# A change to a kernel

A Trainium2 kernel in Tile for eight cores. Each change is traced through the code before it is run; then its result is given, and at the end why.

## The inputs

From the reference program:

~~~python
D_MODEL = 1024
BATCH = 1
SEQ = 2048
DEPTH = 1
D_MIX = D_MODEL
D_CONV = D_MIX // 2
CONV_GROUPS = 8
CONV_GROUP_DIM = D_CONV // CONV_GROUPS
CONV_K_MIX = 3
DN_HEADS = 4
DN_HEAD_DIM = (D_MIX - D_CONV) // DN_HEADS
DN_QK = DN_HEADS * DN_HEAD_DIM
DN_V = DN_HEADS * DN_HEAD_DIM
CONV_K_QKV = 4
CHUNK = 64
FFN_HIDDEN = ((8 * D_MODEL // 3 + 255) // 256) * 256
N_MOD = 6
EPS = 1e-6
P_IN = 3 * D_CONV + 2 * DN_QK + 2 * DN_V + 2 * DN_HEADS
kernel_name = 'hybrid_conv_deltanet_adaln_layer'
_drawn_inputs = setup_float32
def setup_float32(seed: int = 0) -> dict:
    key = jax.random.key(0)
    ks = jax.random.split(key, 20)
    f32 = jnp.float32
    L, D = DEPTH, D_MODEL
    def normal(k, shape, scale):
        return jax.random.normal(k, shape, f32) * scale
    dt = jnp.exp(jax.random.uniform(ks[12], (L, DN_HEADS), f32) * (math.log(0.1) - math.log(0.001)) + math.log(0.001))
    return {
        'x': normal(ks[0], (BATCH, SEQ, D), 1.0),
        'c': normal(ks[1], (BATCH, D), 1.0),
        'w_ada': normal(ks[2], (L, D, N_MOD * D), 0.5 * D ** -0.5),
        'b_ada': normal(ks[3], (L, N_MOD * D), 0.02),
        'w_ada_final': normal(ks[4], (D, 2 * D), 0.5 * D ** -0.5),
        'b_ada_final': normal(ks[5], (2 * D,), 0.02),
        'g_norm_mix': 1.0 + normal(ks[6], (L, D), 0.1),
        'g_norm_ffn': 1.0 + normal(ks[7], (L, D), 0.1),
        'g_norm_final': 1.0 + normal(ks[8], (D,), 0.1),
        'w_in': normal(ks[9], (L, D, P_IN), D ** -0.5),
        'conv_w_mix': normal(ks[10], (L, CONV_K_MIX, D_CONV), CONV_K_MIX ** -0.5),
        'conv_w_qkv': normal(ks[11], (L, CONV_K_QKV, 2 * DN_QK + DN_V), CONV_K_QKV ** -0.5),
        'a_log': jnp.log(jax.random.uniform(ks[13], (L, DN_HEADS), f32, minval=1.0, maxval=16.0)),
        'dt_bias': dt + jnp.log(-jnp.expm1(-dt)),
        'g_conv_out': 1.0 + normal(ks[14], (L, D_CONV), 0.1),
        'g_dn_out': 1.0 + normal(ks[15], (L, DN_HEAD_DIM), 0.1),
        'w_out': normal(ks[16], (L, D_MIX, D), D_MIX ** -0.5),
        'w_gate_up': normal(ks[17], (L, D, 2 * FFN_HIDDEN), D ** -0.5),
        'w_down': normal(ks[18], (L, FFN_HIDDEN, D), FFN_HIDDEN ** -0.5),
    }
def setup_float32(seed=0):
    import zlib
    import numpy as np
    out = dict(_drawn_inputs(seed))
    spreads = {}
    factors = {'a_log': 11.51,
     'g_conv_out': 3.069,
     'g_dn_out': 4.508,
     'g_norm_ffn': 2.769,
     'dt_bias': 2.739}
    for name, (base, spread) in spreads.items():
        noise = np.random.default_rng([zlib.crc32(name.encode()), seed]).standard_normal(out[name].shape)
        drawn = base * np.exp(spread * noise) if base else spread * noise
        out[name] = jnp.asarray(drawn.astype(out[name].dtype))
    for name, factor in factors.items():
        out[name] = (out[name] * factor).astype(out[name].dtype)
    return out
def setup_inputs():
    return {k: jnp.asarray(v).astype(jnp.bfloat16) for k, v in setup_float32(0).items()}
~~~

## The kernel

This version passes the check below. Parts that the changes do not touch are left out, as marked.

~~~python
import concourse.bass as bass
import concourse.tile as tile
from concourse import mybir
from concourse.replica_groups import get_cc_xor_peer_info
BF = mybir.dt.bfloat16
F32 = mybir.dt.float32
ACT = mybir.ActivationFunctionType
ALU = mybir.AluOpType
GROUPS = [list(range(8))]
P = 128
D = 1024
TOK = 256
HB = 260
EPS = 1e-6
NHID = 22
LNEXP = "natural_log_exp_and_others"
SILU = "silu_and_others"
EXP = "exp_and_others"
def input_shard_spec():
    return {}
def kernel(tc, ins, outs):
    nc = tc.nc
    cst_cm = tc.tile_pool(name="cst", bufs=1)
    wp_cm = tc.tile_pool(name="wp", bufs=8)
    ps_cm = tc.psum_pool(name="ps", bufs=2)
    with cst_cm as cst, wp_cm as wp, ps_cm as ps, tc.manual_schedule():
        body(tc, nc, ins, outs, cst, wp, ps)
def body(tc, nc, ins, outs, cst, wp, ps):
# ... lines 29 to 31 left out
    sub, act_, vec, pool, pe = nc.sync, nc.scalar, nc.vector, nc.gpsimd, nc.tensor
    def bank(tag, nm="bk"):
        return ps.tile([P, 512], F32, tag=tag, bufs={"pp": 2, "pd": 4, "po": 2}[tag], name=nm)
    wide = [False, 0]
    def pproj():
        wide[1] += 1
        return bank("po" if wide[0] and wide[1] % 2 else "pp", "pp")
    def pd():
        return bank("pd", "pd")
    def po():
        return bank("po", "po")
    def pt(tag="pd"):
        return ps.tile([P, 1024], BF, tag=tag, bufs={"pp": 2, "pd": 4}[tag], name="pt")
    def mm(o, l, r, start, stop):
        return pe.matmul(o, lhsT=l, rhs=r, start=start, stop=stop)
    def after(inst, dep):
        tc.add_manual_dep(
            inst.ins,
            dep.ins.name,
            mybir.DependencyInfo(mybir.DependencyClass.Sync, mybir.DependencyReason.DATA),
            reason="keep the DMA queues short ahead of an exchange",
        )
    streams = []
    def fill(n=1):
        while n > 0 and streams:
            try:
                next(streams[0])
                n -= 1
            except StopIteration:
                streams.pop(0)
    def finish(gen):
        if gen in streams:
            streams.remove(gen)
            for _ in gen:
                pass
    def add(gen):
        streams.append(gen)
        return gen
    e1_cm = tc.tile_pool(name="e1", bufs=1)
    e1 = e1_cm.__enter__()
    c_rows = cst.tile([8, P], BF, name="c_rows")
# ... lines 73 to 75 left out
    xs = cst.tile([P, 2, D], BF, name="xs")
    xv = x[0, bass.ds(pid * 256, 256), :].rearrange("(t p) d -> p t d", p=P)
    wa = wp.tile([P, 8, 256], BF, tag="wc", name="wa")
    sub.dma_start(out=wa[:], in_=wada[:, bass.ds(pid * 256, 256)].rearrange("(k p) c -> p k c", p=P))
    sub.dma_start(out=xs[:, 0, :], in_=xv[:, 0, :])
    act_.preload_act_table_set(LNEXP)
    xh = e1.tile([4, D], BF, tag="lr", name="xh")
    sub.dma_start(out=xh[:], in_=x[0, bass.ds((pid * 256 + 2044) % 2048, 4), :])
    sub.dma_start(out=xs[:, 1, :], in_=xv[:, 1, :])
    bA = e1.tile([1, 256], BF, name="bA")
    sub.dma_start(out=bA[:], in_=ins["b_ada"][0:1, bass.ds(pid * 256, 256)])
    prm = e1.tile([56, P], BF, name="prm")
    prm2 = e1.tile([25, P], BF, name="prm2")
    sub.dma_start(out=prm[48:56, :], in_=ins["g_norm_mix"][0].rearrange("(f p) -> f p", p=P))
    sub.dma_start(out=prm[0:48, :], in_=ins["conv_w_qkv"][0].rearrange("j (f p) -> (j f) p", p=P))
    def wtile(nm, pool_=None):
        return (pool_ or wp).tile([P, 8, 512], BF, tag="wc", name=nm)
    def wload(t, src, lo=0, hi=512):
        return sub.dma_start(out=t[:, :, lo:hi], in_=src[:, lo:hi].rearrange("(k p) c -> p k c", p=P))
    wk = wtile("wk")
    wload(wk, w_in[0, :, 2048:2560], 0, 256)
    alog = e1.tile([P, 4], BF, name="alog")
    dtb = e1.tile([P, 4], BF, name="dtb")
    wab = e1.tile([P, 8, 8], BF, name="wab")
# ... lines 100 to 102 left out
    ones_b = e1.tile([P, P], BF, name="ones_b")
    pool.memset(ones_b[:], 1.0)
    ident = cst.tile([P, P], BF, name="ident")
    pool.affine_select(out=ident[:], in_=ones_b[:], pattern=[[-1, P]], compare_op=ALU.is_equal, fill=0.0, base=0, channel_multiplier=1)
    zer = e1.tile([P, 512], BF, name="zer")
    vec.memset(zer[:], 0.0)
    eps_t = cst.tile([P, 1], F32, name="eps_t")
    pool.memset(eps_t[:], EPS)
    eps2_t = cst.tile([P, 1], F32, name="eps2_t")
    pool.memset(eps2_t[:], EPS * EPS * P)
    nhalf = cst.tile([P, 8], F32, name="nhalf")
    pool.memset(nhalf[:], -0.5)
    grp = e1.tile([P, P], BF, name="grp")
    pool.memset(grp[:], 0.0)
    pool.memset(grp[0:64, 0:64], 1.0 / 64)
    pool.memset(grp[64:128, 64:128], 1.0 / 64)
    m_incl = e1.tile([P, P], BF, name="m_incl")
    pool.affine_select(out=m_incl[:], in_=ones_b[:], pattern=[[1, P]], compare_op=ALU.is_ge, fill=0.0, base=0, channel_multiplier=-1)
    m_gt = e1.tile([P, P], BF, name="m_gt")
    pool.affine_select(out=m_gt[:], in_=ones_b[:], pattern=[[-1, P]], compare_op=ALU.is_gt, fill=0.0, base=0, channel_multiplier=1)
    m_strict = e1.tile([P, P], BF, name="m_strict")
    pool.tensor_tensor(out=m_strict[:], in0=m_incl[:], in1=ident[:], op=ALU.subtract)
    flagtab = e1.tile([P, 8], F32, name="flagtab")
    pool.memset(flagtab[:], 1.0)
    pool.memset(flagtab[:, 0:1], 0.0)
    def keep_warm(n):
        wps = po()
        for _ in range(n):
            mm(wps[:], ident[:], zer[:], True, True)
    gA = e1.tile([P, 8, 2], F32, name="gA")
# ... lines 133 to 136 left out
    cse = e1.tile([P, 8], F32, name="cse")
    act_.activation(cse[:], tp[:, 0:8], ACT.Exp, scale=-1.0)
    vec.tensor_scalar(out=cse[:], in0=cse[:], scalar1=1.0, scalar2=None, op0=ALU.add)
    vec.reciprocal(out=cse[:], in_=cse[:])
    act_cols = e1.tile([P, 8], BF, name="act_cols")
    vec.tensor_tensor(out=act_cols[:], in0=cse[:], in1=tp[:, 0:8], op=ALU.mult)
    flag = e1.tile([P, 1], F32, name="flag")
    vec.tensor_copy(out=flag[:], in_=flagtab[:, bass.ds(pid, 1)])
# ... lines 145 to 150 left out
    colA = e1.tile([P, 2], F32, name="colA")
    xss = [e1.tile([P, 1], F32, name=f"xss{t}") for t in range(2)]
    xr = [e1.tile([P, 1], F32, name=f"xr{t}") for t in range(2)]
    junk = cst.tile([P, D], BF, name="junk")
    xn = e1.tile([P, 2, D], BF, tag="xnwu", name="xn")
    xT = e1.tile([P, 8, TOK], BF, tag="gb", name="xT")
    cols = e1.tile([P, 56], F32, name="cols")
    colsb = e1.tile([P, 56], BF, name="colsb")
    cols2 = cst.tile([P, 25], F32, name="cols2")
    def x_norm(t):
        act_.activation(junk[:], xs[:, t, :], ACT.Square, accum_out=xss[t][:])
        act_.activation(xr[t][:], xss[t][:], ACT.Ln, scale=1.0 / D, bias=eps_t[:])
        act_.activation(xr[t][:], xr[t][:], ACT.Exp, scale=-0.5)
    def x_scale(t):
        vec.tensor_scalar(out=xn[:, t, :], in0=xs[:, t, :], scalar1=xr[t][:], scalar2=None, op0=ALU.mult)
    def x_transpose(t):
        for half in range(2):
            tp = pt()
            for k in range(4):
                pe.transpose(tp[:, k * P : (k + 1) * P], xn[:, t, (half * 4 + k) * P : (half * 4 + k + 1) * P], ident[:])
            o_ = xT[:, half * 4 : half * 4 + 4, t * P : (t + 1) * P]
            tv = tp[:, 0:512].rearrange("p (k n) -> p k n", n=P)
            if half == 0:
                vec.tensor_copy(out=o_, in_=tv)
            else:
                act_.copy(out=o_, in_=tv)
    x_norm(0)
    hx = pt("pp")
    for k in range(8):
        pe.transpose(hx[:, k * 4 : (k + 1) * 4], xh[:, k * P : (k + 1) * P], ident[0:4, 0:4])
    xhs = e1.tile([P, 8, 4], BF, name="xhs")
    xhq = e1.tile([P, 8, 4], BF, name="xhq")
    rh = e1.tile([P, 4], F32, name="rh")
    vec.tensor_copy(out=colA[:], in_=pr[:, 0:2])
# ... lines 185 to 188 left out
    vec.tensor_copy(out=xhs[:], in_=hx[:, 0:32].rearrange("p (k n) -> p k n", n=4))
    vec.tensor_tensor(out=xhq[:], in0=xhs[:], in1=xhs[:], op=ALU.mult)
# ... lines 191 to 200 left out
    colsk = e1.tile([P, 48], BF, name="colsk")
    vec.tensor_copy(out=cols[:], in_=tpc[:, 0:56])
    vec.tensor_copy(out=colsb[:], in_=tpc[:, 0:56])
    vec.tensor_scalar(out=colsk[:], in0=tpc[:, 0:48], scalar1=0.5, scalar2=None, op0=ALU.mult)
# ... lines 205 to 207 left out
    xhn = e1.tile([P, 8, 4], F32, name="xhn")
    vec.tensor_tensor(out=xhn[:], in0=xhs[:], in1=rh[:].unsqueeze(1).to_broadcast([P, 8, 4]), op=ALU.mult)
    keep_warm(5)
    nA = e1.tile([P, 4], F32, name="nA")
    act_.activation(nA[:], alog[:], ACT.Exp)
    G1 = e1.tile([P, 8], F32, name="G1")
    S1 = gA[:, 0:4, :].rearrange("p r j -> p (r j)")
    vec.scalar_tensor_tensor(out=G1[:], in0=gA[:, 4:8, :].rearrange("p r j -> p (r j)"), scalar=1.0, in1=cols[:, 48:56], op0=ALU.add, op1=ALU.mult)
    hT = e1.tile([P, 8, HB], BF, name="hT")
# ... lines 217 to 221 left out
    hh = e1.tile([P, 8, 4], F32, name="hh")
    vec.scalar_tensor_tensor(out=hh[:], in0=xhn[:], scalar=flag[:], in1=G1[:].unsqueeze(2).to_broadcast([P, 8, 4]), op0=ALU.mult, op1=ALU.mult)
    vec.scalar_tensor_tensor(out=hT[:, :, 0:4], in0=S1.unsqueeze(2).to_broadcast([P, 8, 4]), scalar=flag[:], in1=hh[:], op0=ALU.mult, op1=ALU.add)
    diag = e1.tile([P, 12, 4, P], BF, tag="big", name="diag")
    dmix = e1.tile([P, 3, P], BF, name="dmix")
    qcols = colsb[:, 0:48].rearrange("p (j f) -> p f j", f=12)
    kcols = colsk[:].rearrange("p (j f) -> p f j", f=12)
    def mkdiag(f, eng):
        eng.tensor_tensor(out=diag[:, f], in0=ident[:].unsqueeze(1).to_broadcast([P, 4, P]), in1=(kcols if 4 <= f < 8 else qcols)[:, f, :].unsqueeze(2).to_broadcast([P, 4, P]), op=ALU.mult)
    ident4 = e1.tile([P, 4, P], BF, name="ident4")
    pool.tensor_copy(out=ident4[:], in_=ident[:].unsqueeze(1).to_broadcast([P, 4, P]))
    for f in (4, 5, 6, 7):
        mkdiag(f, pool)
    def fh(ap, i, half=0):
        b = 1 << i
        return ap.rearrange("p (n w) -> p n w", w=2 * b)[:, :, half * b : (half + 1) * b]
    def fh4(ap, i, half=0):
        b = 1 << i
        return ap.rearrange("p h (n w) -> p h n w", w=2 * b)[:, :, :, half * b : (half + 1) * b]
    blkt = e1.tile([P, P], BF, name="blkt")
    blk = [ident[:]]
    off = 0
    for i in range(6):
# ... lines 245 to 247 left out
        src = blk[-1].rearrange("p (n w) -> p n w", w=2)
        pool.tensor_tensor(out=dst, in0=src[:, :, 0], in1=src[:, :, 1], op=ALU.add)
        blk.append(dst)
    TU = [e1.tile([P, 2, 4, P], BF, name=f"TU{t}") for t in range(2)]
    U = [TU[t][:, 1] for t in range(2)]
    Xt = [[TU[t][:, 0]] + [e1.tile([P, 4, P], BF, tag=f"x{t}_{i}", name=f"X{t}_{i}")[:] for i in range(1, 7)] for t in range(2)]
    for t in range(2):
        for a in range(2):
            pool.tensor_copy(out=TU[t][:, a], in_=ident4[:])
    for i in range(1, 7):
        for t in range(2):
            pool.tensor_copy(out=Xt[t][i], in_=ident4[:])
    after(wload(wk, w_in[0, :, 2048:2560], 256, 512), sentA)
    sub.dma_start(out=prm2[0:12, :], in_=ins["conv_w_mix"][0].rearrange("j (f p) -> (j f) p", p=P))
# ... lines 262 to 268 left out
    wb1 = wp.tile([P, 8, 256], BF, tag="wc", name="wb1")
    sub.dma_start(out=wb1[:], in_=ins["w_ada_final"][:, bass.ds(pid * 256, 256)].rearrange("(k p) c -> p k c", p=P))
    bB = e1.tile([1, 768], BF, name="bB")
    sub.dma_start(out=bB[:, 0:512], in_=ins["b_ada"][0:1, bass.ds(pid * 512 + 2048, 512)])
    sub.dma_start(out=bB[:, 512:768], in_=ins["b_ada_final"][:].unsqueeze(0)[:, bass.ds(pid * 256, 256)])
    wq = wtile("wq")
    wload(wq, w_in[0, :, 1536:2048])
# ... lines 276 to 283 left out
    gfin = cst.tile([P, D], BF, name="gfin")
    sub.dma_start(out=gfin[:], in_=ins["g_norm_final"][:].partition_broadcast(P))
    wo = []
    for n in range(2):
        wo.append(wtile(f"wo{n}"))
        wload(wo[n], ins["w_out"][0, :, n * 512 : (n + 1) * 512])
    pab = pd()
    for t in range(2):
# ... lines 292 to 294 left out
    asb = e1.tile([P, 2, 4], F32, name="asb")
    vec.tensor_tensor(out=asb[:], in0=abv[:, :, 0:4], in1=dtb[:].unsqueeze(1).to_broadcast([P, 2, 4]), op=ALU.add)
    nab = e1.tile([P, 2, 4], F32, name="nab")
    vec.scalar_tensor_tensor(out=nab[:], in0=asb[:], scalar=-1.0, in1=asb[:], op0=ALU.mult, op1=ALU.min)
    beta = e1.tile([P, 2, 4], F32, name="beta")
    act_.activation(beta[:], abv[:, :, 4:8], ACT.Exp, scale=-1.0)
    act_.activation(nab[:], nab[:], ACT.Exp)
    up1 = e1.tile([P, 2, 4], F32, name="up1")
    um1 = e1.tile([P, 2, 4], F32, name="um1")
    lnu = e1.tile([P, 2, 4], F32, name="lnu")
    tiny = e1.tile([P, 2, 4], F32, name="tiny")
    vec.tensor_scalar(out=up1[:], in0=nab[:], scalar1=1.0, scalar2=None, op0=ALU.add)
    act_.activation(lnu[:], up1[:], ACT.Ln)
    act_.preload_act_table_set(EXP)
    vec.tensor_scalar(out=um1[:], in0=up1[:], scalar1=-1.0, scalar2=None, op0=ALU.add)
    vec.scalar_tensor_tensor(out=tiny[:], in0=um1[:], scalar=0.0, in1=nab[:], op0=ALU.is_equal, op1=ALU.mult)
    vec.tensor_scalar(out=um1[:], in0=um1[:], scalar1=1e-30, scalar2=None, op0=ALU.max)
    vec.reciprocal(out=um1[:], in_=um1[:])
    vec.tensor_tensor(out=um1[:], in0=um1[:], in1=nab[:], op=ALU.mult)
    vec.tensor_tensor(out=um1[:], in0=um1[:], in1=lnu[:], op=ALU.mult)
    vec.tensor_tensor(out=nab[:], in0=um1[:], in1=tiny[:], op=ALU.add)
    sp = e1.tile([P, 2, 4], F32, name="sp")
    vec.scalar_tensor_tensor(out=sp[:], in0=asb[:], scalar=0.0, in1=nab[:], op0=ALU.max, op1=ALU.add)
    g = e1.tile([P, 2, 4], F32, name="g")
    vec.scalar_tensor_tensor(out=g[:], in0=sp[:], scalar=-1.0, in1=nA[:].unsqueeze(1).to_broadcast([P, 2, 4]), op0=ALU.mult, op1=ALU.mult)
    gall = e1.tile([P, 2, 8], BF, name="gall")
    gf = g[:].rearrange("p t h -> p (t h)")
    vec.tensor_copy(out=gall[:, 0, :], in_=gf)
    vec.tensor_tensor(out=gall[:, 1, :], in0=gf, in1=gall[:, 0, :], op=ALU.subtract)
    def proj_units(wt, f, evac, lo=0, bk=pproj):
        pp = bk()
        for k in range(8):
            mm(pp[:, 0 : HB - lo], wt[:, k, f * P : (f + 1) * P], hT[:, k, lo:HB], k == 0, k == 7)
            if k == 3:
                yield
        evac(pp)
        yield
    def qkv_proj(wt, nm):
        raw = e1.tile([P, 4, HB], BF, tag="raw", bufs=2, name=nm + "_raw")
        def gen(f):
            def ev(pp):
                if nm != "k" or f < 3:
                    act_.copy(out=raw[:, f, :], in_=pp[:, 0:HB])
                else:
                    vec.tensor_copy(out=raw[:, f, :], in_=pp[:, 0:HB])
            return proj_units(wt, f, ev, bk=po if nm == "k" and f > 1 else pproj)
        return raw, gen
    def qkv_conv(raw, base, o, halved=False):
        for f2 in range(2):
            pc = pproj()
            for fi in range(2):
# ... lines 346 to 348 left out
                if fi == 0:
                    yield
            ov_, pv_ = o[:, f2 * 2 : f2 * 2 + 2, :], pc[:].rearrange("p (f n) -> p f n", n=TOK)
            if halved:
                th = e1.tile([P, 2, TOK], F32, tag=("lr", "xnwu")[f2], name="th")
                act_.activation(th[:], pv_, ACT.Tanh)
                vec.scalar_tensor_tensor(out=ov_, in0=th[:], scalar=1.0, in1=pv_, op0=ALU.add, op1=ALU.mult)
            else:
                act_.activation(ov_, pv_, ACT.Silu)
            yield
    def run(gen):
        for _ in gen:
            pass
    kraw, kgen = qkv_proj(wk, "k")
    kT = e1.tile([P, 4, TOK], BF, name="kT")
    vT = e1.tile([P, 4, TOK], BF, name="vT")
    qT = e1.tile([P, 4, TOK], BF, name="qT")
    run(kgen(0))
    run(kgen(1))
    ed_s = e1.tile([P, 2, 4, P], BF, name="ed_s")
    ed_i = e1.tile([P, 2, 4, P], BF, name="ed_i")
    egrow = e1.tile([P, 2, 4, P], BF, name="egrow")
    def mkrD(t):
        rD = e1.tile([P, 2, 4, P], BF, tag="rD", bufs=2, name=f"rD{t}")
        for hl in range(2):
            vec.tensor_tensor(out=rD[:, hl], in0=m_incl[:].unsqueeze(1).to_broadcast([P, 4, P]), in1=gall[:, hl, t * 4 : t * 4 + 4].unsqueeze(2).to_broadcast([P, 4, P]), op=ALU.mult)
        return rD
    def decay_mm(t, rD):
        pD = pd()
        pG = pd()
        for hl in range(2):
            mm(pD[:], m_gt[:], rD[:, hl].rearrange("p h c -> p (h c)"), hl == 0, hl == 1)
        for hl in range(2):
            mm(pG[:], ones_b[:], rD[:, hl].rearrange("p h c -> p (h c)"), hl == 0, hl == 1)
        act_.activation(ed_i[:, t].rearrange("p h c -> p (h c)"), pD[:], ACT.Exp)
        act_.activation(egrow[:, t].rearrange("p h c -> p (h c)"), pG[:], ACT.Exp)
        vec.tensor_tensor(out=ed_s[:, t], in0=ed_i[:, t], in1=m_strict[:].unsqueeze(1).to_broadcast([P, 4, P]), op=ALU.mult)
    rD0 = mkrD(0)
    run(kgen(2))
    rD1 = mkrD(1)
    run(kgen(3))
    pg = pd()
    for a, mat in enumerate((m_incl, m_gt, ones_b)):
        for hl in range(2):
            mm(pg[:, a * 8 : a * 8 + 8], mat[:], gall[:, hl, :], hl == 0, hl == 1)
    ex = e1.tile([P, 24], F32, name="ex")
    act_.activation(ex[:], pg[:, 0:24], ACT.Exp)
    decay_mm(0, rD0)
    ksq = e1.tile([P, 4, TOK], BF, tag="sq", name="ksq")
    def ksquare(f2):
        sl = kT[:, f2 * 2 : f2 * 2 + 2, :]
        vec.tensor_tensor(out=ksq[:, f2 * 2 : f2 * 2 + 2, :], in0=sl, in1=sl, op=ALU.mult)
    kc = qkv_conv(kraw, 4, kT, halved=True)
    next(kc)
    next(kc)
    ksquare(0)
    decay_mm(1, rD1)
    run(kc)
    ksquare(1)
    act_.preload_act_table_set(SILU)
    vec.tensor_scalar(out=beta[:], in0=beta[:], scalar1=1.0, scalar2=None, op0=ALU.add)
    vec.reciprocal(out=beta[:], in_=beta[:])
    vraw, vgen = qkv_proj(wv, "v")
    run(vgen(0))
    v1 = vgen(1)
    next(v1)
    def sumsq_mm(sq):
        pq = pd()
        for t in range(2):
            for h in range(4):
                i = t * 4 + h
                mm(pq[:, i : i + 1], sq[:, h, t * P : (t + 1) * P], ones_b[:, 0:1], True, True)
        return pq
    pkk = []
    for t in range(2):
# ... lines 424 to 427 left out
        pkk.append(p_)
    run(v1)
    pk = sumsq_mm(ksq)
    ktp = []
# ... lines 432 to 436 left out
    ssk = e1.tile([P, 8], F32, name="ssk")
    rk2 = e1.tile([P, 8], F32, name="rk2")
    mv = e1.tile([P, 2, 4], F32, name="mv")
    rk = e1.tile([P, 2, 4], F32, name="rk")
    nk = e1.tile([P, 2, 4], F32, name="nk")
    av = e1.tile([P, 2, 4], F32, name="av")
    kd = e1.tile([P, 2, 4], F32, name="kd")
    def f8(ap):
        return ap.rearrange("p t h -> p (t h)")
    exI = e1.tile([P, 2, 4, P], BF, name="exI")
    for t in range(2):
        pool.tensor_tensor(out=exI[:, t], in0=ident4[:], in1=ex[:, 16 + t * 4 : 20 + t * 4].unsqueeze(2).to_broadcast([P, 4, P]), op=ALU.mult)
    vec.tensor_scalar(out=ssk[:], in0=pk[:, 0:8], scalar1=EPS, scalar2=None, op0=ALU.add)
    vec.reciprocal(out=rk2[:], in_=ssk[:])
    vec.scalar_tensor_tensor(out=f8(mv[:]), in0=rk2[:], scalar=-1.0, in1=f8(beta[:]), op0=ALU.mult, op1=ALU.mult)
    pool.tensor_tensor(out=f8(rk[:]), in0=ssk[:], in1=nhalf[:], op=ALU.pow)
    for f in (8, 9, 10, 11):
        mkdiag(f, pool)
    M = e1.tile([P, 2, 4, P], BF, tag="M", name="M")
    for t in range(2):
        for h in range(4):
            vec.scalar_tensor_tensor(out=M[:, t, h, :], in0=pkk[t][:, h * P : (h + 1) * P], scalar=mv[:, t, h : h + 1], in1=ed_s[:, t, h, :], op0=ALU.mult, op1=ALU.mult)
    XR = e1.tile([P, 2, 4, 2 * P], BF, name="XR")
    kdec = e1.tile([P, 2, 4, P], BF, name="kdec")
    ktok = e1.tile([P, 2, 4, P], BF, name="ktok")
    for t in range(2):
        act_.copy(out=ktok[:, t].rearrange("p h c -> p (h c)"), in_=ktp[t][:, 0:512])
    run(vgen(2))
    run(vgen(3))
    exn = e1.tile([P, 8], F32, name="exn")
    vec.tensor_scalar(out=exn[:], in0=ex[:, 0:8], scalar1=-1.0, scalar2=None, op0=ALU.mult)
    def gen_v():
        yield from qkv_conv(vraw, 8, vT)
    gB = cst.tile([P, 8, 6], F32, name="gB")
    rows = {}
    colB = e1.tile([P, 6], F32, name="colB")
    def gen_vtok():
        tp = pt("pp")
        pe.transpose(tp[:, 0:25], prm2[:], ident[0:25, 0:25])
        vec.tensor_copy(out=cols2[:], in_=tp[:, 0:25])
        for j in range(3):
            pool.tensor_scalar(out=dmix[:, j, :], in0=ident[:], scalar1=cols2[:, j * 4 + 3 : j * 4 + 4], scalar2=None, op0=ALU.mult)
        for t in range(2):
            tp = pt("pp")
            for h in range(4):
                pe.transpose(tp[:, h * P : (h + 1) * P], vT[:, h, t * P : (t + 1) * P], ident[:])
            vec.tensor_tensor(out=XR[:, t, :, P : 2 * P], in0=tp[:, 0:512].rearrange("p (h c) -> p h c", c=P), in1=nk[:, t, :].unsqueeze(2).to_broadcast([P, 4, P]), op=ALU.mult)
            yield
    def gen_B():
        pB = pproj()
        for j in range(6):
            w_, c_ = (wb0, j) if j < 4 else (wb1, j - 4)
            for k in range(8):
                mm(pB[:, j : j + 1], w_[:, k, c_ * P : (c_ + 1) * P], act_cols[:, k : k + 1], k == 0, False)
            mm(pB[:, j : j + 1], bB[:, j * P : (j + 1) * P], ones_b[0:1, 0:1], False, True)
            if j % 2 == 1 and j < 5:
                yield
        vec.tensor_copy(out=colB[:], in_=pB[:, 0:6])
        with tc.collective(replica_groups=GROUPS, shared_outs=[gB[:]], sems=1) as cc:
            inc = cc.remote_dma_broadcast_einops(gB[:], colB[:], remote_sem=cc.sems[0], repeat="R p f -> S p R f")
            cc.wait_inc(cc.sems[0], inc, acquire=[gB[:]])
        yield
    G2 = cst.tile([P, 8], F32, name="G2")
    S2 = cst.tile([P, 8], F32, name="S2")
    def gen_B2():
        gbb = e1.tile([P, 48], BF, name="gbb")
        vec.tensor_copy(out=gbb[:], in_=gB[:].rearrange("p r j -> p (r j)"))
        tB = pt("pp")
        pe.transpose(tB[0:48, 0:P], gbb[:], ident[:])
        gbr = e1.tile([48, P], BF, name="gbr")
        vec.tensor_copy(out=gbr[:], in_=tB[0:48, 0:P])
        vec.scalar_tensor_tensor(out=G2[:].rearrange("p (r j) -> p r j", j=4), in0=gB[:, 4:6, 0:4], scalar=1.0, in1=cols2[:, 12:20].rearrange("p (r j) -> p r j", j=4), op0=ALU.add, op1=ALU.mult)
        vec.tensor_copy(out=S2[:].rearrange("p (r j) -> p r j", j=4), in_=gB[:, 2:4, 0:4])
        gd = nc.dram_tensor("mod_rows", [8, 768], BF)
        sub.dma_start(out=gd[:, :].rearrange("r (b p) -> (r b) p", p=P), in_=gbr[:])
        for nm in ("gm", "gf", "so", "go"):
            rows[nm] = cst.tile([P, D], BF, name="row_" + nm)
        for nm, blocks in (
            ("gm", [(0, 0, 0, 512), (512, 1, 0, 512)]),
            ("gf", [(0, 6, 0, 512), (512, 7, 0, 512)]),
            ("so", [(r * 256, r, 512, 256) for r in range(4)]),
            ("go", [((r - 4) * 256, r, 512, 256) for r in range(4, 8)]),
        ):
            for dst, r, src, n in blocks:
                sub.dma_start(out=rows[nm][:, dst : dst + n], in_=gd[r, src : src + n].partition_broadcast(P))
        yield
    qraw, qgen = qkv_proj(wq, "q")
    qsq = e1.tile([P, 4, TOK], BF, tag="sq", name="qsq")
    qdT = e1.tile([P, 2, 4, P], BF, name="qdT")
    attT = e1.tile([P, 2, 4, P], BF, name="attT")
    def q_conv(f):
        qa = e1.tile([P, TOK], F32, tag="qa", bufs=2, name="qa")
        vec.tensor_scalar(out=qa[:], in0=qraw[:, f, 1 : 1 + TOK], scalar1=cols[:, f : f + 1], scalar2=None, op0=ALU.mult)
        for j in range(1, 4):
            vec.scalar_tensor_tensor(out=qa[:], in0=qraw[:, f, 1 + j : 1 + j + TOK], scalar=cols[:, j * 12 + f : j * 12 + f + 1], in1=qa[:], op0=ALU.mult, op1=ALU.add)
        silus.append(lambda: act_.activation(qT[:, f, :], qa[:], ACT.Silu))
    def gen_q():
        for f in range(4):
            yield from qgen(f)
            lagged.append(lambda f=f: q_conv(f))
    def gen_q2():
        for t in range(2):
            vec.tensor_tensor(out=qdT[:, t], in0=qT[:, :, t * P : (t + 1) * P], in1=egrow[:, t], op=ALU.mult)
        for t in range(2):
            pkq = pd()
            for h in range(4):
                mm(pkq[:, h * P : (h + 1) * P], kT[:, h, t * P : (t + 1) * P], qT[:, h, t * P : (t + 1) * P], True, True)
            vec.tensor_tensor(out=attT[:, t], in0=pkq[:].rearrange("p (h c) -> p h c", c=P), in1=ed_i[:, t], op=ALU.mult)
            yield
    zT = e1.tile([P, 4, TOK], BF, tag="xnwu", name="zT")
    def gen_z():
        for f in range(4):
            yield from proj_units(wz, f, lambda pp: act_.activation(zT[:, f, :], pp[:, 0:TOK], ACT.Silu), lo=4)
    yT = cst.tile([P, 8, TOK], BF, name="yT")
    ya = [None, None]
    def gen_conv():
        ysq = [None, None]
        def ya_norm(f2):
            pn = pproj()
            mm(pn[:], grp[:], ysq[f2][:].rearrange("p f n -> p (f n)"), True, True)
            rr = e1.tile([P, 2, TOK], BF, tag="rrb", name="rrb")
            lr = e1.tile([P, 512], F32, tag="lr", name="lr")
            act_.activation(lr[:], pn[:], ACT.Ln, bias=eps_t[:])
            act_.activation(rr[:].rearrange("p f n -> p (f n)"), lr[:], ACT.Exp, scale=-0.5)
            yield
            for fi in range(2):
                f = f2 * 2 + fi
                vec.scalar_tensor_tensor(out=yT[:, f, :], in0=ya[f2][:, fi, :], scalar=cols2[:, 20 + f : 21 + f], in1=rr[:, fi, :], op0=ALU.mult, op1=ALU.mult)
        for f in range(4):
            gcs = e1.tile([P, HB], BF, tag="gcs", bufs=2, name="gcs")
            us = e1.tile([P, HB], BF, tag="us", bufs=2, name="us")
            acc = e1.tile([P, TOK], F32, tag="acc", bufs=2, name="acc")
            yield from proj_units(wgc, f, lambda pp: act_.copy(out=gcs[:], in_=pp[:, 0:HB]))
            if f == 3:
                yn = ya_norm(0)
                next(yn)
            yield from proj_units(whc, f, lambda pp: vec.tensor_tensor(out=us[:], in0=pp[:, 0:HB], in1=gcs[:], op=ALU.mult))
            if f % 2 == 0:
                ya[f // 2] = e1.tile([P, 2, TOK], BF, tag=f"x{f // 2}_4", name=f"ya{f // 2}")
            yo = ya[f // 2][:, f % 2, :]
            if f < 3:
                act_.activation(acc[:], us[:, 2 : 2 + TOK], ACT.Copy, scale=cols2[:, f : f + 1])
                gb = proj_units(wgb, f, lambda pp: vec.tensor_tensor(out=yo, in0=pp[:, 0:TOK], in1=acc[:], op=ALU.mult), lo=4)
                next(gb)
                yield
                for j in (1, 2):
                    vec.scalar_tensor_tensor(out=acc[:], in0=us[:, 2 + j : 2 + j + TOK], scalar=cols2[:, j * 4 + f : j * 4 + f + 1], in1=acc[:], op0=ALU.mult, op1=ALU.add)
                yield from gb
            else:
                gbs = e1.tile([P, TOK], BF, tag="gcs", bufs=2, name="gbs")
                yield from proj_units(wgb, f, lambda pp: act_.copy(out=gbs[:], in_=pp[:, 0:TOK]), lo=4)
                pc = pproj()
                for j in range(3):
                    mm(pc[:, 0:TOK], dmix[:, j, :], us[:, 2 + j : 2 + j + TOK], j == 0, j == 2)
                vec.tensor_tensor(out=yo, in0=pc[:, 0:TOK], in1=gbs[:], op=ALU.mult)
                yield
            if f % 2 == 1:
                ysq[f // 2] = e1.tile([P, 2, TOK], BF, tag=f"x{f // 2}_5", name="ysq")
                vec.tensor_tensor(out=ysq[f // 2][:], in0=ya[f // 2][:], in1=ya[f // 2][:], op=ALU.mult)
            if f == 3:
                run(yn)
        run(ya_norm(1))
    gq = add(gen_q())
    gv = add(gen_v())
    gb_ = gen_B()
    gvt = gen_vtok()
    gz = gen_z()
    gc_ = gen_conv()
    def gen_mid():
        for g in (gb_, gc_, gb_, gc_, gb_, gc_, gvt, gc_, gc_, gc_, gvt, gc_, gc_, gc_, gc_, gc_, gc_):
            next(g)
            yield
        run(gvt)
        run(gen_B2())
    gm_ = add(gen_mid())
    add(gz)
    def key_masks():
        for t in range(2):
            vec.tensor_tensor(out=ed_i[:, t], in0=ed_i[:, t], in1=m_incl[:].unsqueeze(1).to_broadcast([P, 4, P]), op=ALU.mult)
    def key_scales():
        vec.tensor_tensor(out=nk[:], in0=rk[:], in1=ssk[:].rearrange("p (t h) -> p t h", h=4), op=ALU.mult)
        vec.tensor_tensor(out=av[:], in0=rk[:], in1=beta[:], op=ALU.mult)
        vec.tensor_tensor(out=f8(kd[:]), in0=f8(rk[:]), in1=ex[:, 8:16], op=ALU.mult)
        for t in range(2):
            pool.tensor_tensor(out=kdec[:, t], in0=ktok[:, t], in1=kd[:, t, :].unsqueeze(2).to_broadcast([P, 4, P]), op=ALU.mult)
            pool.tensor_tensor(out=ed_i[:, t], in0=ed_i[:, t], in1=rk[:, t, :].unsqueeze(2).to_broadcast([P, 4, P]), op=ALU.mult)
            pool.tensor_tensor(out=XR[:, t, :, 0:P], in0=ktok[:, t], in1=exn[:, t * 4 : t * 4 + 4].unsqueeze(2).to_broadcast([P, 4, P]), op=ALU.mult)
    T = [TU[0][:, 0], TU[1][:, 0]]
    lagged = []
    wide[0] = True
    silus = []
    for i in range(7):
        b = 1 << i
        nb = P // (2 * b)
        for t in range(2):
# ... lines 632 to 635 left out
            vec.copy_predicated(
                out=fh4(Xt[t][i], i),
                mask=second.unsqueeze(1).to_broadcast([P, 4, nb, b]),
                data=px[:, 0:256].rearrange("p (h n w) -> p h n w", h=4, w=b),
            )
# ... lines 641 to 650 left out
        if lagged and i > 0:
            lagged.pop(0)()
        fill(2)
        for t in range(2):
            X = Xt[t][i]
# ... lines 656 to 661 left out
                mm(pu[:, 256 + h * 64 : 256 + (h + 1) * 64], X[:, h, :], fh(ident[:] if i == 0 else U[t][:, h, :], i, 1), True, True)
            if both:
                base = fh4(T[t], i)
                lst = list(base.ap)
                o_ = bass.AP(base.tensor, base.offset, [lst[0], (512 + b, 2), (2 * b, 4 * nb), (1, b)])
                act_.copy(out=o_, in_=pu[:].rearrange("p (a m w) -> p a m w", a=2, w=b))
            else:
                act_.copy(out=fh4(U[t], i, 1), in_=pu[:, 256:512].rearrange("p (h n w) -> p h n w", h=4, w=b))
        fill(2)
    finish(gm_)
    while lagged:
        lagged.pop(0)()
    while silus:
        silus.pop(0)()
    g2 = gen_q2()
    WUt = [e1.tile([P, 4, 2 * P], BF, tag="rD", bufs=2, name=f"WU{t}") for t in range(2)]
    gbuf = e1.tile([P, 8, 1024], BF, tag="gb", name="gbuf")
    cmP = tc.collective(replica_groups=GROUPS, shared_outs=[gbuf[:]], sems=1)
    ccP = cmP.__enter__()
    def wu(t):
        for h2 in range(2):
            pw = pd()
            for hi in range(2):
                h = h2 * 2 + hi
                mm(pw[:, hi * 256 : (hi + 1) * 256], U[t][:, h, :], XR[:, t, h, :], True, True)
            for hi in range(2):
                h = h2 * 2 + hi
                if h2 == 0:
                    act_.activation(WUt[t][:, h, :], pw[:, hi * 256 : (hi + 1) * 256], ACT.Copy, scale=av[:, t, h : h + 1])
                else:
                    vec.tensor_scalar(out=WUt[t][:, h, :], in0=pw[:, hi * 256 : (hi + 1) * 256], scalar1=av[:, t, h : h + 1], scalar2=None, op0=ALU.mult)
    wu(0)
    wu(1)
    Pa = e1.tile([P, 4, P], BF, name="Pa")
    Qa = e1.tile([P, 4, P], BF, name="Qa")
    PbT = e1.tile([P, 4, P], BF, name="PbT")
    fill(2)
    pP, pQ = pd(), pd()
    for h in range(4):
        mm(pP[:, h * P : (h + 1) * P], kdec[:, 0, h, :], WUt[0][:, h, 0:P], True, True)
    vec.tensor_tensor(out=Pa[:].rearrange("p h c -> p (h c)"), in0=pP[:], in1=exI[:, 0].rearrange("p h c -> p (h c)"), op=ALU.add)
    for h in range(4):
        mm(pQ[:, h * P : (h + 1) * P], kdec[:, 0, h, :], WUt[0][:, h, P:], True, True)
    for h in range(4):
        mm(pb[:, h * P : (h + 1) * P], WUt[1][:, h, 0:P], kdec[:, 1, h, :], False, h == 3)
    act_.copy(out=PbT[:].rearrange("p h c -> p (h c)"), in_=pb[:])
    act_.copy(out=Qa[:].rearrange("p h c -> p (h c)"), in_=pQ[:])
    fill(2)
    send = e1.tile([P, 4, 2 * P], BF, tag="send", name="send")
    ppt = pd()
    for h in range(4):
        mm(ppt[:, h * P : (h + 1) * P], Pa[:, h, :], PbT[:, h, :], True, True)
    act_.copy(out=send[:, :, 0:P], in_=ppt[:].rearrange("p (h c) -> p h c", c=P))
    pqq = pd()
    for h in range(4):
        mm(pqq[:, h * P : (h + 1) * P], PbT[:, h, :], Qa[:, h, :], True, False)
        mm(pqq[:, h * P : (h + 1) * P], kdec[:, 1, h, :], WUt[1][:, h, P:], False, True)
    vec.tensor_copy(out=send[:, :, P : 2 * P], in_=pqq[:].rearrange("p (h c) -> p h c", c=P))
    inc = ccP.remote_dma_broadcast_einops(gbuf[:], send[:].rearrange("p h c -> p (h c)"), remote_sem=ccP.sems[0], repeat="R p f -> S p R f")
    ccP.wait_inc(ccP.sems[0], inc, acquire=[gbuf[:]])
    cmP.__exit__(None, None, None)
    def fold_o(n, k2):
        pool.tensor_tensor(out=wo[n][:, k2 * 2 : k2 * 2 + 2, :], in0=wo[n][:, k2 * 2 : k2 * 2 + 2, :], in1=rows["gm"][:, n * 512 : (n + 1) * 512].unsqueeze(1).to_broadcast([P, 2, 512]), op=ALU.mult)
    RT = [e1.tile([P, 4, P], BF, tag=f"x{t}_1", name=f"RT{t}") for t in range(2)]
    RPT = e1.tile([P, 4, P], BF, tag="x0_2", name="RPT")
    o_ps = [po(), po()]
    def gen_R():
        act_.activation(qsq[:], qT[:], ACT.Square, scale=0.128)
        for t in range(2):
            pr = pd()
            for h in range(4):
                mm(pr[:, h * P : (h + 1) * P], WUt[t][:, h, 0:P], attT[:, t, h, :], True, True)
            vec.tensor_tensor(out=RT[t][:].rearrange("p h c -> p (h c)"), in0=qdT[:, t].rearrange("p h c -> p (h c)"), in1=pr[:], op=ALU.add)
        yield
        for t in range(2):
            for h in range(4):
                mm(o_ps[t][:, h * P : (h + 1) * P], WUt[t][:, h, P:], attT[:, t, h, :], h == 0, False)
            yield
        prp = pd()
        for h in range(4):
            mm(prp[:, h * P : (h + 1) * P], Pa[:, h, :], RT[1][:, h, :], True, True)
        act_.copy(out=RPT[:].rearrange("p h c -> p (h c)"), in_=prp[:])
        for h in range(4):
            mm(o_ps[1][:, h * P : (h + 1) * P], Qa[:, h, :], RT[1][:, h, :], False, False)
        yield
    gR = gen_R()
    streams.remove(gz)
    def gen_mix():
        for g in (g2, g2, gz, gz, gz, gz, gR, gc_, gc_, gR, gc_, gc_, gR, gc_, gc_, gR):
            next(g)
            yield
        act_.preload_act_table_set(LNEXP)
    Sall = e1.tile([P, 8, 4, P], BF, tag="big", name="Sall")
    pool.memset(Sall[:, 0], 0.0)
    for k2 in range(4):
        for n in range(2):
            fold_o(n, k2)
    add(gen_mix())
    add(gc_)
    fill(17)
    gv4 = gbuf[:].rearrange("p r (h c) -> p r h c", c=2 * P)
    first = act_.copy(out=Sall[:, 1], in_=gv4[:, 0, :, P : 2 * P])
    wgu = ins["w_gate_up"][0]
    gus = []
    def gu_load(c):
        wt = wp.tile([P, 8, 2, 256], BF, tag="wc", name=f"gu{c}")
        for z in range(2):
            ld = sub.dma_start(out=wt[:, :, z, :], in_=wgu[:, z * 2816 + c * 256 : z * 2816 + (c + 1) * 256].rearrange("(k p) c -> p k c", p=P))
            if c == 0:
                after(ld, first)
        gus.append(wt)
    for c in range(6):
        gu_load(c)
    for i in range(1, 7):
        src = gv4[:, 0, :, P : 2 * P] if i == 1 else Sall[:, i]
        for h2 in range(2):
            pS = pd()
            for hi in range(2):
                h = h2 * 2 + hi
                mm(pS[:, hi * P : (hi + 1) * P], gv4[:, i, h, 0:P], src[:, h, :], True, True)
            pv = pS[:, 0:256].rearrange("p (h c) -> p h c", c=P)
            vec.tensor_tensor(out=Sall[:, i + 1, h2 * 2 : h2 * 2 + 2, :], in0=pv, in1=gv4[:, i, h2 * 2 : h2 * 2 + 2, P : 2 * P], op=ALU.add)
            if h2 == 0:
                fill(1)
    S = Sall[:, bass.ds(pid, 1)].rearrange("p o h c -> p (o h) c")
    for t in range(2):
# ... lines 788 to 791 left out
    oz = [e1.tile([P, 4, P], BF, tag=f"x{t}_6", name=f"oz{t}") for t in range(2)]
# ... lines 793 to 795 left out
    py = [[pd(), pd()], [pd(), pd()]]
    for t in range(2):
        vec.scalar_tensor_tensor(out=oz[t][:], in0=o_ps[t][:].rearrange("p (h c) -> p h c", c=P), scalar=cols2[:, 24:25], in1=zT[:, :, t * P : (t + 1) * P], op0=ALU.mult, op1=ALU.mult)
    def out_x(t):
        for n in range(2):
            mm(py[t][n][:], ident[:], xs[:, t, n * 512 : (n + 1) * 512], True, False)
    def out_k(t, ks):
        for n in range(2):
            for k in ks:
                mm(py[t][n][:], yT[:, k, t * P : (t + 1) * P], wo[n][:, k, :], False, k == 7)
    out_x(0)
    finish(gc_)
    out_x(1)
    for t in range(2):
        p_ = pproj()
        mm(p_[:].rearrange("p (h c) -> p h c", c=P), ones_b[:], qsq[:, :, t * P : (t + 1) * P], True, False)
        mm(p_[:], ones_b[:], osq[t], False, True)
        pss.append(p_)
    out_k(0, (0, 1))
    out_k(0, (2, 3))
    for t in range(2):
        lr = e1.tile([P, 512], F32, tag="lr", name="lro")
        rr = e1.tile([P, 4, P], BF, tag=f"x{t}_3", name="rro")
        act_.activation(lr[:], pss[t][:], ACT.Ln, scale=1.0 / P, bias=eps2_t[:])
        act_.activation(rr[:].rearrange("p h c -> p (h c)"), lr[:], ACT.Exp, scale=-0.5)
        vec.tensor_tensor(out=yT[:, 4:8, t * P : (t + 1) * P], in0=oz[t][:], in1=rr[:], op=ALU.mult)
    act_.preload_act_table_set(SILU)
    out_k(1, (0, 1))
    e1_cm.__exit__(None, None, None)
    l1_cm = tc.tile_pool(name="l1", bufs=1, reuse_waits="tile")
    l1 = l1_cm.__enter__()
    x1 = l1.tile([P, 2, D], F32, name="x1")
    h2T = l1.tile([P, 8, TOK], BF, name="h2T")
    s1 = l1.tile([P, 2, 2], F32, name="s1")
    r1 = l1.tile([P, 2], F32, name="r1")
    RD = D ** -0.5
    def out_sq(t):
        for n in range(2):
            act_.activation(junk[:, n * 512 : (n + 1) * 512], py[t][n][:], ACT.Square, scale=RD, accum_out=s1[:, t, n : n + 1])
    xbs = []
    def norm2a(t):
        vec.scalar_tensor_tensor(out=r1[:, t : t + 1], in0=s1[:, t, 0:1], scalar=EPS, in1=s1[:, t, 1:2], op0=ALU.add, op1=ALU.add)
        pool.tensor_tensor(out=r1[:, t : t + 1], in0=r1[:, t : t + 1], in1=nhalf[:, 0:1], op=ALU.pow)
        xb = l1.tile([P, D], BF, tag="xb", bufs=2, name="xb")
        act_.activation(xb[:, 0:512], py[t][0][:], ACT.Copy, scale=r1[:, t : t + 1])
        vec.tensor_scalar(out=xb[:, 512:1024], in0=py[t][1][:], scalar1=r1[:, t : t + 1], scalar2=None, op0=ALU.mult)
        xbs.append(xb)
    TB = (0, 1, 0, 1, 0, 1, 0, 0)
    TP = (0, 0, 1, 1, 2, 2, 3, 4)
    def norm2b(t):
        xb = xbs[t]
        tps = [pt("pp"), pt("pp")]
        for k in range(8):
            pe.transpose(tps[TB[k]][:, TP[k] * P : (TP[k] + 1) * P], xb[:, k * P : (k + 1) * P], ident[:])
        for k in range(8):
            o_ = h2T[:, k, t * P : (t + 1) * P]
            tp = tps[TB[k]][:, TP[k] * P : (TP[k] + 1) * P]
            if k % 2 == 0 or k == 7:
                vec.tensor_scalar(out=o_, in0=tp, scalar1=G2[:, k : k + 1], scalar2=S2[:, k : k + 1], op0=ALU.mult, op1=ALU.add)
            else:
                act_.activation(o_, tp, ACT.Identity, scale=G2[:, k : k + 1], bias=S2[:, k : k + 1])
    def gu_mm(bk, i, lo, hi):
        wt = gus[i // 2]
        ci = i % 2
        for z in range(2):
            for k in range(8):
                mm(bk[:, z * 256 + lo : z * 256 + hi], wt[:, k, z, ci * P : (ci + 1) * P], h2T[:, k, lo:hi], k == 0, k == 7)
    NE = 4
    def x1_copy(t):
        for n in range(2):
            sl = x1[:, t, n * 512 : (n + 1) * 512]
            if n == 0:
                act_.copy(out=sl, in_=py[t][n][:])
            else:
                vec.tensor_copy(out=sl, in_=py[t][n][:])
    out_k(0, (4, 5, 6, 7))
    out_sq(0)
    norm2a(0)
    out_k(1, (2, 3, 4, 5, 6, 7))
    x1_copy(0)
    norm2b(0)
    out_sq(1)
    norm2a(1)
    early = [bank(tg) for tg in ("po", "po", "pd", "pd")]
    for i in range(NE):
        gu_mm(early[i], i, 0, 128)
    norm2b(1)
    x1_copy(1)
    for i in range(NE):
        gu_mm(early[i], i, 128, 256)
    acts = l1.tile([P, NHID, TOK], BF, name="acts")
    wdn = ins["w_down"][0]
    wd = []
    def wd_load(c):
        nk_ = 4 if c < 5 else 2
        t_ = l1.tile([P, 4, D], BF, name=f"wd{c}")
        sub.dma_start(out=t_[:, 0:nk_, :], in_=wdn[c * 512 : c * 512 + nk_ * P, :].rearrange("(k p) n -> p k n", p=P))
        wd.append(t_)
# ... lines 894 to 897 left out
    oall = [l1.tile([P, 8, D], BF, name=f"oall{t}") for t in range(2)]
# ... lines 899 to 902 left out
    for i in range(NHID):
# ... lines 904 to 908 left out
        sg = l1.tile([P, TOK], BF, tag="sg", bufs=3, name="sg")
        act_.activation(sg[:], bk[:, 0:256], ACT.Silu)
        vec.tensor_tensor(out=acts[:, i, :], in0=bk[:, 256:512], in1=sg[:], op=ALU.mult)
        if i == 5:
            vec.scalar_tensor_tensor(out=rows["go"][:], in0=rows["go"][:], scalar=1.0, in1=gfin[:], op0=ALU.add, op1=ALU.mult)
        want = 0 if i < 10 else min(NHID, (i - 9) * 2)
        while folded < want:
            c, k = folded // 4, folded % 4
            vec.tensor_tensor(out=wd[c][:, k, :], in0=wd[c][:, k, :], in1=rows["gf"][:], op=ALU.mult)
            folded += 1
    ccO.wait_entry_barrier(synchronizes=[oall[0][:], oall[1][:]])
    s2 = l1.tile([P, 2, 3], F32, name="s2")
    r2 = l1.tile([P, 2], F32, name="r2")
# ... lines 922 to 937 left out
    for t in range(2):
        zt = l1.tile([P, D], BF, tag="zt", bufs=2, name="zt")
        pieces = [(0, 512), (512, 1024)] if t == 0 else [(0, 512), (512, 768), (768, 1024)]
        for n, (lo, hi) in enumerate(pieces):
            pdn = pd()
            for i in range(NHID):
# ... lines 944 to 946 left out
            act_.activation(junk[:, lo:hi], sl, ACT.Square, scale=RD, accum_out=s2[:, t, n : n + 1])
            vec.tensor_tensor(out=zt[:, lo:hi], in0=sl, in1=rows["go"][:, lo:hi], op=ALU.mult)
            if n == 1 and t == 1:
                vec.tensor_tensor(out=s2[:, t, 0:1], in0=s2[:, t, 0:1], in1=s2[:, t, 1:2], op=ALU.add)
        last = len(pieces) - 1
        vec.scalar_tensor_tensor(out=r2[:, t : t + 1], in0=s2[:, t, 0:1], scalar=EPS, in1=s2[:, t, last : last + 1], op0=ALU.add, op1=ALU.add)
        pool.tensor_tensor(out=r2[:, t : t + 1], in0=r2[:, t : t + 1], in1=nhalf[:, 0:1], op=ALU.pow)
        fin = l1.tile([P, D], BF, tag="fin", bufs=2, name="fin")
        for n in range(2):
            sl = slice(n * 512, (n + 1) * 512)
            vec.scalar_tensor_tensor(out=fin[:, sl], in0=zt[:, sl], scalar=r2[:, t : t + 1], in1=rows["so"][:, sl], op0=ALU.mult, op1=ALU.add)
        if t == 0:
            ship(0, [(0, D)], ccO.sems[0:1], fin)
# ... lines 960 to 964 left out
~~~

## The check

Each version is built for the chip and then run in the instruction-level simulator with its race detector on. The run must end, and the outputs must be finite and agree with the reference within bounds. A version can fail by a data race, a semaphore race, a deadlock, NaN or inf, wrong values, a read of memory that it has not written, or a refusal by the build. The simulator fills memory that was never written with NaN and refuses most reads of bytes that still belong to an earlier tile. Tile gives a tile its slot at its first write; tiles of one tag take their slots in the order in which the code first writes them, while other ready work may be reordered; a deadlock over slots is found when the kernel is built. The race detector takes semaphore waits and drains, with what follows from them, as order. Queue order serves between TensorE's matmuls and transposes, except in the row-tile case below; on another engine it does not order a compute instruction's write after an earlier compute instruction's read, whatever the distance. It also counts as data races, when nothing orders them, two engines on one PSUM bank and 32-partition quadrant, reads included; two matmuls from different row tiles of one tiling mode into one bank and quadrant; and two Pool instructions in which different Q7 cores both read or both write the same 16 partitions, the cores being counted from each operand's start partition. A wait on an engine's compute instruction covers its earlier compute instructions. Most reads of SBUF or PSUM bytes last written under another tensor's name are refused, padding included.

## Change 1, to the kernel above

~~~diff
--- before.py
+++ after.py
@@ -567,9 +567,6 @@
             us = e1.tile([P, HB], BF, tag="us", bufs=2, name="us")
             acc = e1.tile([P, TOK], F32, tag="acc", bufs=2, name="acc")
             yield from proj_units(wgc, f, lambda pp: act_.copy(out=gcs[:], in_=pp[:, 0:HB]))
-            if f == 3:
-                yn = ya_norm(0)
-                next(yn)
             yield from proj_units(whc, f, lambda pp: vec.tensor_tensor(out=us[:], in0=pp[:, 0:HB], in1=gcs[:], op=ALU.mult))
             if f % 2 == 0:
                 ya[f // 2] = e1.tile([P, 2, TOK], BF, tag=f"x{f // 2}_4", name=f"ya{f // 2}")
@@ -583,31 +580,33 @@
                     vec.scalar_tensor_tensor(out=acc[:], in0=us[:, 2 + j : 2 + j + TOK], scalar=cols2[:, j * 4 + f : j * 4 + f + 1], in1=acc[:], op0=ALU.mult, op1=ALU.add)
                 yield from gb
             else:
+                yn = ya_norm(0)
+                next(yn)
                 gbs = e1.tile([P, TOK], BF, tag="gcs", bufs=2, name="gbs")
                 yield from proj_units(wgb, f, lambda pp: act_.copy(out=gbs[:], in_=pp[:, 0:TOK]), lo=4)
                 pc = pproj()
                 for j in range(3):
                     mm(pc[:, 0:TOK], dmix[:, j, :], us[:, 2 + j : 2 + j + TOK], j == 0, j == 2)
                 vec.tensor_tensor(out=yo, in0=pc[:, 0:TOK], in1=gbs[:], op=ALU.mult)
-                yield
             if f % 2 == 1:
                 ysq[f // 2] = e1.tile([P, 2, TOK], BF, tag=f"x{f // 2}_5", name="ysq")
                 vec.tensor_tensor(out=ysq[f // 2][:], in0=ya[f // 2][:], in1=ya[f // 2][:], op=ALU.mult)
             if f == 3:
                 run(yn)
+                yield
         run(ya_norm(1))
-    gq = add(gen_q())
-    gv = add(gen_v())
+    gq = gen_q()
+    gv = gen_v()
     gb_ = gen_B()
     gvt = gen_vtok()
     gz = gen_z()
     gc_ = gen_conv()
     def gen_mid():
-        for g in (gb_, gc_, gb_, gc_, gb_, gc_, gvt, gc_, gc_, gc_, gvt, gc_, gc_, gc_, gc_, gc_, gc_):
+        for g in (gq, gq, gq, gq, gq, gb_, gq, gb_, gq, gb_, gq, gv, gv, gv, gv, gc_, gc_, gc_, gvt, gc_, gc_, gvt, gc_, gb2, gc_, gc_, gc_, gc_, gc_, gc_):
             next(g)
             yield
         run(gvt)
-        run(gen_B2())
+    gb2 = gen_B2()
     gm_ = add(gen_mid())
     add(gz)
     def key_masks():
@@ -668,6 +667,8 @@
             else:
                 act_.copy(out=fh4(U[t], i, 1), in_=pu[:, 256:512].rearrange("p (h n w) -> p h n w", h=4, w=b))
         fill(2)
+    def fold_o(n, k2):
+        pool.tensor_tensor(out=wo[n][:, k2 * 2 : k2 * 2 + 2, :], in0=wo[n][:, k2 * 2 : k2 * 2 + 2, :], in1=rows["gm"][:, n * 512 : (n + 1) * 512].unsqueeze(1).to_broadcast([P, 2, 512]), op=ALU.mult)
     finish(gm_)
     while lagged:
         lagged.pop(0)()
@@ -690,6 +691,8 @@
                     act_.activation(WUt[t][:, h, :], pw[:, hi * 256 : (hi + 1) * 256], ACT.Copy, scale=av[:, t, h : h + 1])
                 else:
                     vec.tensor_scalar(out=WUt[t][:, h, :], in0=pw[:, hi * 256 : (hi + 1) * 256], scalar1=av[:, t, h : h + 1], scalar2=None, op0=ALU.mult)
+    fold_o(0, 0)
+    fold_o(1, 0)
     wu(0)
     wu(1)
     Pa = e1.tile([P, 4, P], BF, name="Pa")
@@ -720,8 +723,6 @@
     inc = ccP.remote_dma_broadcast_einops(gbuf[:], send[:].rearrange("p h c -> p (h c)"), remote_sem=ccP.sems[0], repeat="R p f -> S p R f")
     ccP.wait_inc(ccP.sems[0], inc, acquire=[gbuf[:]])
     cmP.__exit__(None, None, None)
-    def fold_o(n, k2):
-        pool.tensor_tensor(out=wo[n][:, k2 * 2 : k2 * 2 + 2, :], in0=wo[n][:, k2 * 2 : k2 * 2 + 2, :], in1=rows["gm"][:, n * 512 : (n + 1) * 512].unsqueeze(1).to_broadcast([P, 2, 512]), op=ALU.mult)
     RT = [e1.tile([P, 4, P], BF, tag=f"x{t}_1", name=f"RT{t}") for t in range(2)]
     RPT = e1.tile([P, 4, P], BF, tag="x0_2", name="RPT")
     o_ps = [po(), po()]
@@ -747,20 +748,21 @@
     gR = gen_R()
     streams.remove(gz)
     def gen_mix():
-        for g in (g2, g2, gz, gz, gz, gz, gR, gc_, gc_, gR, gc_, gc_, gR, gc_, gc_, gR):
+        for n, g in enumerate((g2, g2, gz, gz, gz, gz, gR, gc_, gc_, gR, gc_, gc_, gR, gc_, gc_, gR, gc_)):
+            if n == 13:
+                act_.preload_act_table_set(LNEXP)
             next(g)
             yield
-        act_.preload_act_table_set(LNEXP)
     Sall = e1.tile([P, 8, 4, P], BF, tag="big", name="Sall")
     pool.memset(Sall[:, 0], 0.0)
-    for k2 in range(4):
+    for k2 in range(1, 4):
         for n in range(2):
             fold_o(n, k2)
     add(gen_mix())
     add(gc_)
-    fill(17)
+    fill(18)
     gv4 = gbuf[:].rearrange("p r (h c) -> p r h c", c=2 * P)
-    first = act_.copy(out=Sall[:, 1], in_=gv4[:, 0, :, P : 2 * P])
+    first = vec.tensor_copy(out=Sall[:, 1], in_=gv4[:, 0, :, P : 2 * P])
     wgu = ins["w_gate_up"][0]
     gus = []
     def gu_load(c):
@@ -804,15 +806,14 @@
             for k in ks:
                 mm(py[t][n][:], yT[:, k, t * P : (t + 1) * P], wo[n][:, k, :], False, k == 7)
     out_x(0)
+    out_x(1)
     finish(gc_)
-    out_x(1)
     for t in range(2):
         p_ = pproj()
         mm(p_[:].rearrange("p (h c) -> p h c", c=P), ones_b[:], qsq[:, :, t * P : (t + 1) * P], True, False)
         mm(p_[:], ones_b[:], osq[t], False, True)
         pss.append(p_)
-    out_k(0, (0, 1))
-    out_k(0, (2, 3))
+    out_k(0, (0, 1, 2, 3))
     for t in range(2):
         lr = e1.tile([P, 512], F32, tag="lr", name="lro")
         rr = e1.tile([P, 4, P], BF, tag=f"x{t}_3", name="rro")
@@ -820,7 +821,6 @@
         act_.activation(rr[:].rearrange("p h c -> p (h c)"), lr[:], ACT.Exp, scale=-0.5)
         vec.tensor_tensor(out=yT[:, 4:8, t * P : (t + 1) * P], in0=oz[t][:], in1=rr[:], op=ALU.mult)
     act_.preload_act_table_set(SILU)
-    out_k(1, (0, 1))
     e1_cm.__exit__(None, None, None)
     l1_cm = tc.tile_pool(name="l1", bufs=1, reuse_waits="tile")
     l1 = l1_cm.__enter__()
@@ -871,7 +871,7 @@
     out_k(0, (4, 5, 6, 7))
     out_sq(0)
     norm2a(0)
-    out_k(1, (2, 3, 4, 5, 6, 7))
+    out_k(1, (0, 1, 2, 3, 4, 5, 6, 7))
     x1_copy(0)
     norm2b(0)
     out_sq(1)
~~~

### Trace

1. The hunks, in order.
 - gen_conv: `ya_norm(0)` starts later, after the `whc` projection of f=3. The yield of f=3 moves after `run(yn)`. Touches tags `rrb`, `lr`, `gcs` and banks from `pproj`.
 - Streams: `gq` and `gv` are no longer added. gen_mid now steps `gq`, `gb_`, `gv`, `gc_`, `gvt` and `gb2` from one tuple. gen_B2 becomes the generator `gb2`.
 - `fold_o` is defined earlier, and two calls are placed before `wu(0)`. They touch `wo[0]`, `wo[1]` and `rows["gm"]`.
 - gen_mix: one more `gc_`, the table preload at n==13, `fill(18)`. The `Sall[:, 1]` copy moves from ScalarE to VectorE.
 - `out_x(1)` goes ahead of `finish(gc_)`. `out_k(0, ...)` calls are merged, and `out_k(1, (0, 1))` is merged into a later call.

2. gen_conv yields. For f=0..2: 2 (`wgc`) + 2 (`whc`) + 1 bare + 1 left from `gb` = 6. For f=3 before: 2+2+2+1 = 7. After: 2+2+2+1 = 7. The total stays 25. gen_mid takes 3+2+1+6 = 12 in the new tuple, which equals the old count. gen_mix takes 7, reaching 19, and `finish(gc_)` drains the rest if `gc_` is still in `streams`; it was added by `add(gc_)`. No StopIteration arises from `gc_`.

3. Is `ya_norm(0)` fed at its new place? `ysq[0]` is written after f=1, long before f=3. `next(yn)` runs to the yield after the Exp; `run(yn)` then writes `yT[:, 0..1]`. `rrb` has one buffer, and `ya_norm(1)` starts only after `run(yn)`, so its first write follows the last reader in code order. The move closes.

4. Other generators in the new tuple.
 - gen_B yields at j=1, j=3 and at its end: 3. The tuple has `gb_` three times, so the exchange is issued.
 - gen_v: the printed structure of qkv_conv gives per f2 one yield at fi==0 and one after the Silu, 4 in all (its matmul lines are left out). `gv` appears four times, and the fourth call already executed the last Silu, so `vT` is complete.
 - gen_vtok yields 2, then `run(gvt)` drains it.
 - gen_B2 does all its work before its single yield. `gb2` is assigned before the first `next` of gen_mid, and stands after both `gvt` entries, so `cols2` exists.

5. Now `gq`. proj_units is
 `if k == 3: yield`, then `evac(pp)`, then `yield`:
 two yields per f, eight for four f. gen_q is
 `yield from qgen(f)` followed by `lagged.append(lambda f=f: q_conv(f))`.
 By hand: next 1 stops at k==3 of f=0. Next 2 evacuates f=0 and stops. Next 3 appends q_conv(0) and starts f=1. Next 5 appends q_conv(1), next 7 appends q_conv(2) and starts f=3. Next 8 evacuates f=3 and stops at the second yield. The append of q_conv(3) needs a ninth next.

6. How many times is `gq` stepped? The tuple starts with five, then one after each of three `gb_` entries: 5+3 = 8. Previously `gq` sat in `streams`, and `fill` called `next(streams[0])` until StopIteration; that ninth call ran the append. Now it is not in `streams`, so `fill` never sees it. `finish(gm_)` drains gen_mid only, whose tail has `run(gvt)` and no `run(gq)`. Nor would a `finish(gq)` act, given its test `if gen in streams`. No printed line steps `gq` a ninth time; some lines of the solve loop are left out and unchanged, and are not guessed at.

7. What does the missing q_conv(3) leave undone? `while lagged: lagged.pop(0)()` runs only q_conv(0..2), and each appends one Silu to `silus`. The only printed writer of `qT` is `act_.activation(qT[:, f, :], qa[:], ACT.Silu)`. So `qT[:, 3, :]`, 256 bf16 = 512 bytes on each partition, has no writer. `qT` itself has its slot because heads 0 to 2 are written, so allocation offers no objection.

8. The first reader: gen_mix steps `g2` first, or an earlier fill reaches it never, since `g2` is in no stream. There, `vec.tensor_tensor(out=qdT[:, t], in0=qT[:, :, t * P : (t + 1) * P], ...)` covers all four heads, head 3 included. `pkq` for h=3 and the Square into `qsq` read the same bytes. This happens on every schedule and every core. The bytes hold the NaN fill, and would spread through `qdT`, `attT` and `RT` to `o_ps`.

9. Remaining places. The tuple has 5+6+4+3+1+2+1+1+1+6 = 30 entries, against 28 printed solve-loop fills; `finish(gm_)` takes the others. The two later `fill(2)` calls step `gz` four times and gen_mix four more, its eight yields. The first `gvt` is the 19th step in both versions (8+4+7 and 15+4), so `nk` is no earlier needed. `ya[0]`, tag `x0_4`, is first written on step 21 in both, the first fill of i=5, after the solve is done with X0_4.

10. PSUM: `pB` lives from step 6 to step 10, and only one `pproj` (f=3 of `gq`) comes in between, so no slot cycle arises there. `fold_o(0, 0)` reads `rows["gm"]`, filled by `gb2` before `finish(gm_)` ends. `Sall[:, 1]` by VectorE copies SBUF to SBUF, a legal operand pair. The later `out_k(1, ...)` still has its start in `out_x(1)` and its stop at k==7. The extra preload affects table choice; by the Trainium skill's ScalarE page, copies are in every set, and the Silu calls of `gz` end at n==5.

11. Weighing: the certain fault is the read of `qT[:, 3, :]`, which nothing writes because `gq` gets eight steps where nine are needed. It precedes the NaN that it would yield downstream, so the forecast is a read of never-written memory, with NaN as the close alternative label.

Verdict before the run: it reads memory that it has not written, or goes out of bounds (chance of passing: 5 in 100).

### Result

The version read memory that it had not written, or went out of bounds.

~~~text
concourse.bass_interp.WorkerFailure: Worker process crashed during simulation: 1 (exit code 1), 2 (exit code 1), 3 (exit code 1), 4 (exit code 1), 5 (exit code 1), 6 (exit code 1), 7 (exit code 1), 8 (exit code 1)
Worker 1 raised RuntimeError: Attempt to read data for sbuf tensor qT_432 (id: 95) accessed memory that's uninitialized
(The other workers' errors are in this exception's `raised`, and on stderr.)
~~~

## Trying a fix

Steps 5 to 7 found this: `qT_432` in the message is `qT`, whose head 3 lacks a Silu because the changed tuple steps `gq` eight times. A repair must drain `gq` before `gv` starts, where `fill` once did; a bare ninth `next` would raise StopIteration inside `gen_mid`.

~~~diff
--- before.py
+++ after.py
@@ -604,4 +604,6 @@
     def gen_mid():
         for g in (gq, gq, gq, gq, gq, gb_, gq, gb_, gq, gb_, gq, gv, gv, gv, gv, gc_, gc_, gc_, gvt, gc_, gc_, gvt, gc_, gb2, gc_, gc_, gc_, gc_, gc_, gc_):
+            if g is gv:
+                run(gq)
             next(g)
             yield
~~~

The drain appends `q_conv(3)` at step 12, in the fills of i=2, so i=4 can pop it as in the version that passed, and head 3 gets its Silu. The step count and the PSUM banks stay as they were. The new use is a fourth `qa` in two slots, which rests on left-out lines issuing earlier Silus likely at the same places. A race hidden behind the first fault remains the smaller risk. Chance of passing: 84 in 100.

The patched version passed the check.

The run confirms that the ninth resumption of `gq` supplies head 3; the patched version was not run on a chip. The patch cures the fault and gives up no part of the change. "A repair must drain `gq` before `gv` starts" is too strong: what is needed is the append before the `while lagged:` loop after the solve. A `run(gq)` beside `run(gvt)` is another place, untested. The forecast guessed at left-out lines for the `qa` slots.

## Why change 1 failed

The deciding rule comes from the code: text after a generator's last yield runs only on one more call. Before the change `fill` made that call, because `gq` sat in `streams` and was run to StopIteration. The refusal of unwritten reads comes from the check. The first reader in code order is the all-heads `qdT` multiply in `gen_q2`. A chip would be harmed too, as head 3 of q would be whatever SBUF held; not run on a chip.

The trace in hindsight. Steps 5 to 7 decided it, and the patched version, which only adds the drain of `gq`, confirms it.

Step 7 is false in that `while lagged: lagged.pop(0)()` "runs only q_conv(0..2)". Those three are appended on steps 3, 5 and 9, and the `lagged.pop(0)()` of the solve loop runs them at i=1, 2 and 3, so the later `while` finds an empty list. The conclusion that q_conv(3) never runs stands.

Step 9 is false in "first written on step 21 in both": `yo` is written in the sixth `gc_` call, which is step 22 before and step 23 after. Step 21 is the fifth call, which writes `acc` and issues the first four `gb` matmuls, but not `yo`. Its conclusion stands, since i=5 covers steps 21 to 24.

Step 2's "No StopIteration arises from `gc_`" holds inside gen_mid and gen_mix only. The last step of `fill(18)` is the twentieth call of `gc_`, and the six `fill(1)` calls bring it to 26 against 25 yields. So the last of them ends `gc_`, `fill` catches the StopIteration, and `finish(gc_)` has nothing left to drain; this does no harm. Step 10's "extra preload" is also wrong: the diff moves that preload to n==13 and adds none.

Step 4's count of four for `gen_v` rests on qkv_conv, partly left out. The patched version keeps the rest of the change, and its pass settles the slot, bank and `fold_o` doubts for the simulator.

To carry over. When a generator moves from a list drained until StopIteration to a fixed sequence of `next` calls, count its yields and check whether any work stands after the last one. Such work needs one more call than there are yields.
